# A change to a kernel

A Trainium2 kernel in raw Bass. Each change is traced through the code before it is run; then its result is given, and at the end why.

## The inputs

From the reference program:

~~~python
D_MODEL = 1024
BATCH = 1
SEQ = 256
DEPTH = 2
GRID_W = 64
NA_HEADS = 8
NA_HEAD_DIM = 64
NA_WIDTH = NA_HEADS * NA_HEAD_DIM
NA_KR_MAX = 8
NA_KW = 16
HY_WIDTH = 512
HY_SHORT = 3
HY_POS_BANDS = 16
HY_POS_DIM = 1 + 2 * HY_POS_BANDS
HY_FFN_HIDDEN = 64
HY_DECAY_TARGET = 1e-2
HY_FAST_PCT = 0.3
HY_SLOW_PCT = 1.5
HY_FILTER_SCALE = 0.03
N_BRANCHES = 2
IN_WIDTH = 3 * NA_WIDTH + 3 * HY_WIDTH + N_BRANCHES * D_MODEL
PEER_HEADS = 8
PEER_NKEYS = 128
PEER_N = PEER_NKEYS * PEER_NKEYS
PEER_DKEY = 256
PEER_TOPK = 16
PEER_CHUNK = 128
EPS = 1e-6
kernel_name = "hybrid_na_hyena_peer_encoder"
_drawn_inputs = setup_inputs
def setup_inputs(seed: int = 0) -> dict:
    key = jax.random.key(seed)
    ks = iter(jax.random.split(key, 32))
    def nrm(shape, scale):
        return jax.random.normal(next(ks), shape, jnp.float32) * scale
    return {
        "x": nrm((BATCH, SEQ, D_MODEL), 1.0),
        "norm1_g": 1.0 + nrm((DEPTH, D_MODEL), 0.02),
        "w_in": nrm((DEPTH, D_MODEL, IN_WIDTH), D_MODEL ** -0.5),
        "gate_b": nrm((DEPTH, N_BRANCHES, D_MODEL), 0.02),
        "na_q_g": 1.0 + nrm((DEPTH, NA_HEAD_DIM), 0.02),
        "na_k_g": 1.0 + nrm((DEPTH, NA_HEAD_DIM), 0.02),
        "na_rpb": nrm((DEPTH, NA_HEADS, 2 * NA_KR_MAX - 1, 2 * NA_KW - 1), 0.02),
        "hy_conv_w": nrm((DEPTH, HY_SHORT, 3 * HY_WIDTH), HY_SHORT ** -0.5),
        "hy_conv_b": nrm((DEPTH, 3 * HY_WIDTH), 0.02),
        "hy_w1": nrm((DEPTH, HY_POS_DIM, HY_FFN_HIDDEN), HY_POS_DIM ** -0.5),
        "hy_b1": nrm((DEPTH, HY_FFN_HIDDEN), 0.02),
        "hy_freq": 1.0 + nrm((DEPTH, HY_FFN_HIDDEN), 0.02),
        "hy_w2": nrm((DEPTH, HY_FFN_HIDDEN, HY_FFN_HIDDEN), HY_FFN_HIDDEN ** -0.5),
        "hy_b2": nrm((DEPTH, HY_FFN_HIDDEN), 0.02),
        "hy_w3": nrm((DEPTH, HY_FFN_HIDDEN, 2 * HY_WIDTH), HY_FILTER_SCALE * HY_FFN_HIDDEN ** -0.5),
        "hy_bias": nrm((DEPTH, HY_WIDTH), 1.0),
        "w_up_na": nrm((DEPTH, NA_WIDTH, D_MODEL), NA_WIDTH ** -0.5),
        "w_up_hy": nrm((DEPTH, HY_WIDTH, D_MODEL), HY_WIDTH ** -0.5),
        "w_out": nrm((DEPTH, D_MODEL, D_MODEL), D_MODEL ** -0.5),
        "norm2_g": 1.0 + nrm((DEPTH, D_MODEL), 0.02),
        "peer_wq": nrm((DEPTH, D_MODEL, PEER_HEADS * PEER_DKEY), D_MODEL ** -0.5),
        "peer_subkeys": nrm((DEPTH, PEER_HEADS, 2, PEER_NKEYS, PEER_DKEY // 2), (PEER_DKEY // 2) ** -0.5),
        "peer_u": nrm((DEPTH, PEER_N, D_MODEL), D_MODEL ** -0.5),
        "peer_v": nrm((DEPTH, PEER_N, D_MODEL), D_MODEL ** -0.5),
    }
def setup_inputs(seed=0):
    import zlib
    import numpy as np
    out = dict(_drawn_inputs(seed))
    spreads = {}
    factors = {'gate_b': 8.0,
     'na_q_g': 8.0,
     'na_k_g': 8.0,
     'na_rpb': 8.0,
     'hy_b1': 8.0,
     'hy_freq': 8.0,
     'hy_b2': 8.0,
     'norm2_g': 8.0,
     'peer_wq': 2.918,
     'peer_subkeys': 2.918,
     'peer_u': 3.248,
     'peer_v': 2.905}
    for name, (base, spread) in spreads.items():
        noise = np.random.default_rng([zlib.crc32(name.encode()), seed]).standard_normal(out[name].shape)
        drawn = base * np.exp(spread * noise) if base else spread * noise
        out[name] = __import__('jax').numpy.asarray(drawn.astype(out[name].dtype))
    for name, factor in factors.items():
        out[name] = (out[name] * factor).astype(out[name].dtype)
    return out
~~~

## The kernel

This version passes the check below. Parts that the changes do not touch are left out, as marked.

~~~python
import math
from contextlib import ExitStack
import numpy as np
import concourse.bass as bass
from concourse import mybir
from concourse.alu_op_type import AluOpType as ALU
P = 128
D = 1024
S = 256
DEPTH = 2
GRID_W = 64
ROWS = S // GRID_W
NH = 8
HD = 64
KR_MAX = 8
KW = 16
HW = 512
BANDS = 16
POS = 1 + 2 * BANDS
FFN = 64
PH = 8
NK = 128
TOPK = 16
EPS = 1e-6
KT = D // P
TT = S // P
RING = 4
HT = D // 2
T_QK, T_V, T_HY, T_GATE = 0, 8, 12, 24
T_UP, T_OUT, T_WQ, T_U = 40, 48, 56, 72
T_VT = T_U + NK
TILES = T_VT + NK
GROUPS = TILES // RING
AHEAD = 2
SORTED = 52
ROUTED = 60
FULL, SHORT = 3, 4
CANDS = FULL * TOPK + (TOPK - FULL) * SHORT
ONES = 8
LOW_AT = 80
PACE = 233
TOK = 4
# ... lines 43 to 50 stand in the diff
WARM = 20
F32 = mybir.dt.float32
BF16 = mybir.dt.bfloat16
F32R = mybir.dt.float32r
U32 = mybir.dt.uint32
ACT = mybir.ActivationFunctionType
AX = mybir.AxisListType.X
POOL_TILES = T_VT
LOWEST = -3.0e38
MAGIC = 1.5 * 2.0 ** 23
TWO_PI_HI = 6.28125
TWO_PI_LO = 2.0 * math.pi - TWO_PI_HI
PI_BELOW = 3.1415925
class Signal:
    def __init__(self, sem, per_layer):
        self.sem, self.per_layer = sem, per_layer
    def at(self, layer, count):
        return layer * self.per_layer + count
def encoder_kernel(nc, x_in, stream, subkeys, cols, ffn_cols, w1_in, w2_in, w3_in, skip_in, rpb_in,
                   pos_in, dft_in, decay_in, spread_in, mask_in, mats_in, iota_in, out):
    ctx = ExitStack()
    with ctx:
        def sb(name, shape, dt=F32):
            return ctx.enter_context(nc.sbuf_tensor(name, shape, dt))
        def sem(name):
            return ctx.enter_context(nc.semaphore(name))
        def sig(name, per_layer):
            return Signal(sem(name), per_layer)
        arena_at = (nc.sbuf_base + 31) // 32 * 32
        arena = sb("arena", [P, NK * S])
        ring = sb("ring", [P, RING, D])
        xT = sb("xT", [P, KT, S])
        act_parts = sb("act_parts", [P, 2, KT, S], F32R)
        act_hi, act_lo = act_parts[:, 0, :, :], act_parts[:, 1, :, :]
        w_hi = sb("w_hi", [P, 2 * AHEAD, HT], F32R)
        w_lo = sb("w_lo", [P, 2 * AHEAD, HT], F32R)
        e_hi = sb("e_hi", [P, AHEAD, S], F32R)
        e_lo = sb("e_lo", [P, AHEAD, S], F32R)
        mats = sb("mats", [P, 3, P])
        iota = sb("iota", [P, P])
        iota_k = sb("iota_k", [P, TOPK])
        eps_col = sb("eps_col", [P, 1])
        iota_t = sb("iota_t", [P, NK, 2], BF16)
        cols_sb = sb("cols_sb", [P, DEPTH, N_COLS])
        half_gate_b = sb("half_gate_b", [P, DEPTH, 16])
        v_rms = sb("v_rms", [P, 3, TT])
        norm_tmp = sb("norm_tmp", [P, 3, S])
        soft = sb("soft", [P, 2, 3, TT])
        slotT = sb("slotT", [P, 5, S], BF16)
        table_dummy = sb("table_dummy", [P, 1])
        token_col = sb("token_col", [P, 1])
        place_u = sb("place_u", [P, PH * TOPK], U32)
        weight_u = sb("weight_u", [P, PH * TOPK])
        weights_out = nc.dram_tensor("weights_out", (NK * NK * S, 1), F32, kind="Internal").ap()
# ... lines 105 to 108 left out
        bank = [ctx.enter_context(nc.psum_tensor(f"bank{i}", [P, 512], F32)) for i in range(8)]
# ... lines 110 to 143 left out
        h1, h2, arg, turns = part(61, P), part(62, P), part(63, P), part(64, P)
# ... lines 145 to 170 left out
        pick = part(112, PH * TOPK, TOPK)
        top_s = part(120, 2 * PH, TOPK)
        top_i = part(121, 2 * PH, TOPK, dt=U32)
        top_if = part(122, PH, 2, TOPK)
        place_f = part(123, PH * TOPK)
        best_i = part(123.5, PH, TOPK, dt=U32)
        rank = part(124, 2, PH * TOPK, dt=U32)
        rank_f = part(125, 2, PH * TOPK)
        best_all = part(126, TT, PH * TOPK)
        expd = part(127, TT, PH * TOPK)
# ... lines 181 to 185 left out
        iota_ps = bank[4][:, NK:NK + TOPK]
        index_ps = bank[4][:, S:2 * S].rearrange("p (h s k) -> p h s k", s=2, k=TOPK)
        second_ps = bank[5][:, 0:PH * TOPK].rearrange("p (h k) -> p h k", k=TOPK)
# ... lines 189 to 212 left out
        lo_ready = [sig(f"lo_ready{half}", TILES) for half in range(2)]
# ... lines 214 to 285 left out
        places_made = sem("places_made")
        spread_out = sem("spread_out")
# ... lines 288 to 306 left out
        def _(sp):
            def load(n, slot):
                sp.dma_start(ring[:, slot, :], stream[bass.ds(n, 1), :, :].rearrange("a p n -> (a p) n")
                             ).then_inc(ring_full[slot].sem, 16)
            def refill(turn, slot):
                for half in range(2):
                    sp.wait_ge(lo_ready[half].sem, turn * RING + (slot + 1 - RING))
                load(turn * RING + slot, slot)
            def layer_loads(l):
# ... lines 316 to 328 left out
                def taps(slot):
                    if slot == 0:
                        small(taps_in, spread, spread_in)
                    elif slot == 1:
                        small(taps_in, w3, w3_in[at].rearrange("a p b n -> (a p) b n"))
                    elif slot == 3:
                        small(taps_in, skip[0:1, :], skip_in[at, :])
                        small(taps_in, decay[:, :, :], decay_in)
                for slot in range(RING):
                    refill(l * GROUPS + 1, slot)
                    taps(slot)
                for r in range(ROWS):
                    for slot in (2 * (r % 2), 2 * (r % 2) + 1):
                        refill(l * GROUPS + 2 + r // 2, slot)
                        if slot % 2 == 0:
                            offsets(r)
                small(tables_in, mask, mask_in)
                for slot in range(RING):
                    refill(l * GROUPS + 4, slot)
                    if slot % 2 == 0:
                        two = slice(slot, slot + 2)
                        small(tables_in, dft[:, two, :, :], dft_in[:, two, :, :])
                with sp.Fori(l * GROUPS + 5, (l + 1) * GROUPS) as turn:
                    for slot in range(RING):
                        refill(turn, slot)
            def load_x(b):
                two = slice(2 * b, 2 * b + 2)
                sp.dma_start(xT[:, two, :], x_in[:, two, :]).then_inc(x_loaded[b], 16)
            def load_half(tile, half):
                columns = slice(half * HT, (half + 1) * HT)
                sp.dma_start(ring[:, tile, columns], stream[tile:tile + 1, :, columns].rearrange("a p n -> (a p) n")
                             ).then_inc((head_loaded[tile], ring_full[tile].sem)[half], 16)
            load_half(0, 0)
            load_x(0)
            load_half(1, 0)
            load_x(1)
            load_x(2)
            load_half(0, 1)
            load_x(3)
            load_half(1, 1)
            sp.dma_start(iota[:, :], iota_in).then_inc(iota_in_sbuf, 16)
            sp.dma_start(mats[:, :, :], mats_in).then_inc(mats_loaded, 16)
            load(2, 2)
            load(3, 3)
            for l in range(DEPTH):
                layer_loads(l)
                if l + 1 < DEPTH:
                    for slot in range(RING):
                        refill((l + 1) * GROUPS, slot)
            for b in range(KT // 2):
                two = slice(2 * b, 2 * b + 2)
                sp.wait_ge(x_summed.sem, x_summed.at(DEPTH - 1, b + 1))
                sp.dma_start(out[:, two, :], xT[:, two, :]).then_inc(stored, 16)
            sp.wait_ge(stored, 16 * (KT // 2))
        def low_parts(eng, l, i, tile, halves=(0, 1)):
            for half in halves:
                eng.wait_ge(hi_ready.sem, hi_ready.at(l, i * (2 * RING) + (2 * tile + half + 1)))
                part_ = 2 * (tile % AHEAD) + half
                eng.tensor_tensor(w_lo[:, part_, :], ring[:, tile % RING, half * HT:(half + 1) * HT],
                                  w_hi[:, part_, :].bitcast(F32), ALU.subtract).then_inc(lo_ready[half].sem, 1)
        @block.gpsimd
        def _(pool):
            def low_half(l, tile, half, nr):
                pool.wait_ge(hi_ready.sem, hi_ready.at(l, nr))
                part_ = 2 * (tile % AHEAD) + half
                pool.tensor_tensor(w_lo[:, part_, :], ring[:, tile % RING, half * HT:(half + 1) * HT],
                                   w_hi[:, part_, :].bitcast(F32), ALU.subtract).then_inc(lo_ready[half].sem, 1)
            def pool_layer(l):
                if l:
                    pool.wait_ge(layer_chain, l)
                for half in range(2):
                    for tile in range(AHEAD):
# ... lines 401 to 419 stand in the diff
                        "p a t -> p (a t)"), e_hi[:, n % AHEAD, :].bitcast(F32), ALU.subtract
                        ).then_inc(e_lo_ready.sem, 1)
                expert_low(0, 0)
# ... lines 423 to 439 stand in the diff
            def high_wait(l, i, tile):
                slot = ring_full[tile % RING]
                act.wait_ge(slot.sem, slot.at(l, i * 16 + 16 * (tile // RING + 1)))
                if tile >= AHEAD:
                    act.wait_ge(tile_done.sem, tile_done.at(l, i * RING + (tile + 1 - AHEAD)))
            def high_half(tile, half):
                nc.scalar.activation(w_hi[:, 2 * (tile % AHEAD) + half, :],
                                     ring[:, tile % RING, half * HT:(half + 1) * HT], ACT.Copy
                                     ).then_inc(hi_ready.sem, 1)
            def high_parts(l, i, tile):
                high_wait(l, i, tile)
                for half in range(2):
                    high_half(tile, half)
            act.dma_start(cols_sb[:, :, :], cols).then_inc(cols_in, 16)
            def act_layer(l):
                n_split = [0]
                col = cols_sb[:, l, :]
                def split_next():
                    n = n_split[0]
                    n_split[0] += 1
                    high_parts(l, 0, n)
                def link(ins):
                    steps[0] += 1
                    ins.then_inc(act_chain, 1)
                    act.wait_ge(act_chain, steps[0])
                def root(tmp, src, n, done):
                    nc.scalar.activation(tmp[0:n, 0, :], src, ACT.Sqrt, bias=eps_col[0:n, :]).then_inc(done, 1)
                def load_table(function):
                    nc.scalar.activation(table_dummy[:, :], eps_col[:, :], function)
                def tile_wait(tile):
                    assert n_split[0] == tile + AHEAD
                    split_next()
                def copy_tile(tile, m, dst):
                    tile_wait(tile)
                    nc.scalar.activation(dst, bank[m % 4][:, 0:S], ACT.Copy).then_inc(tile_copied.sem, 1)
                def raw_high(n, k, src):
                    gain = (C_G1, C_G2)[n - 1]
                    nc.scalar.activation(raw_hi[n][:, k, :], src, ACT.Copy,
                                         scale=col[:, gain + k:gain + k + 1]).then_inc(raw_hi_ready.sem, 1)
                def x_pair(b):
                    if l:
                        return delta[b][:, :]
                    return xT[:, 2 * b:2 * b + 2, :].rearrange("p a t -> p (a t)")
                def raw_high_pair(b):
                    if l:
                        act.wait_ge(x_summed.sem, x_summed.at(l - 1, b + 1))
                    else:
                        act.wait_ge(x_loaded[b], 16)
# ... lines 488 to 512 left out
                def first_half(tile):
                    slot = ring_full[tile]
                    if l:
                        act.wait_ge(slot.sem, slot.at(l, 16))
# ... lines 517 to 523 left out
                def second_half(tile):
                    if not l:
                        slot = ring_full[tile]
                        act.wait_ge(slot.sem, slot.at(l, 16))
# ... lines 528 to 530 left out
                def next_halves(tile, between):
                    slot = ring_full[tile]
                    act.wait_ge(slot.sem, slot.at(l, 16))
# ... lines 534 to 683 left out
                def query_low(w, s, first=False):
                    act.wait_ge(tile_done.sem, tile_done.at(l, w * RING + (T_WQ + s + 1)))
                    if not first:
# ... lines 687 to 701 left out
                with act.Fori(2, (T_U - T_WQ) // RING) as w:
# ... lines 703 to 710 left out
                def first_low(i, n):
                    act.wait_ge(tile_done.sem, tile_done.at(l, i * RING + (T_U + n + 1)))
                    nc.scalar.activation(first_lo[:, n % RING, :], bank[n % 4][:, S:2 * S], ACT.Copy
                                         ).then_inc(first_lo_ready.sem, 1)
                def gelu(i, n):
                    act.wait_ge(first_sum.sem, first_sum.at(l, i * RING + (n + 1)))
                    nc.scalar.activation(experts[:, bass.ds(i * RING + n, 1), :].rearrange("p a t -> p (a t)"),
                                         bank[n % 4][:, 0:S], ACT.Gelu_apprx_tanh).then_inc(gelu_done.sem, 1)
                def gelus(first, count):
                    with act.Fori(0, count // RING) as i:
                        for s in range(RING):
                            first_low(i, first + s)
                            high_parts(l, i, T_U + first + s + AHEAD)
                            gelu(i, first + s - 2)
                def expert_high(i, n):
                    nc.scalar.activation(e_hi[:, n % AHEAD, :], experts[:, bass.ds(i * RING + n, 1), :].rearrange(
                        "p a t -> p (a t)"), ACT.Copy).then_inc(e_hi_ready.sem, 1)
                def late_gelu(i, n, to=fresh):
                    act.wait_ge(tile_done.sem, tile_done.at(l, i * RING + (T_U + ROUTED + n + 1)))
                    nc.scalar.activation(u_lo[:, n % 2, :], bank[n % 2][:, S:2 * S], ACT.Copy
                                         ).then_inc(u_lo_ready.sem, 1)
                    high_parts(l, i, T_U + ROUTED + n + AHEAD)
# ... lines 733 to 738 left out
                for n in range(RING):
                    first_low(0, n)
                    high_parts(l, 0, T_U + n + AHEAD)
# ... lines 742 to 744 left out
                for n in range(SORTED - 2 * RING, SORTED):
                    first_low(0, n)
                    high_parts(l, 0, T_U + n + AHEAD)
# ... lines 748 to 761 left out
                with act.Fori(0, TGROUPS // RING) as i:
# ... lines 763 to 770 left out
                def v_parts(i, n):
                    act.wait_ge(tile_done.sem, tile_done.at(l, i * RING + (T_VT + n + 1)))
                    expert_high(i, n + AHEAD)
                    high_parts(l, i, T_VT + n + AHEAD)
# ... lines 775 to 778 left out
                with act.Fori(0, NK // RING - 2) as i:
# ... lines 780 to 803 left out
        def _(dve):
# ... lines 805 to 808 left out
            def dve_layer(l):
# ... lines 810 to 814 left out
                def refine(tmp, src, t, y, n):
                    y0 = tmp[0:n, 1, :]
                    link(V.reciprocal(y0, tmp[0:n, 0, :]))
                    link(V.scalar_tensor_tensor(t, src, EPS, y0, ALU.add, ALU.mult))
                    link(V.scalar_tensor_tensor(t, t, -0.5, y0, ALU.mult, ALU.mult))
                    return V.scalar_tensor_tensor(y, t, 1.5, y0, ALU.add, ALU.mult)
# ... lines 821 to 825 left out
                def add_squares(nr, total, squares):
# ... lines 827 to 829 left out
                    else:
                        dve.wait_ge(sq_used.sem, sq_used.at(l, nr))
                        ins = V.tensor_tensor(total, total, squares, ALU.add)
# ... lines 833 to 873 left out
                def sine_argument(n, b):
                    dve.wait_ge(ffn_done.sem, ffn_done.at(l, n))
                    link(V.tensor_scalar(arg, bank[5][:, 0:P], ffn_col[:, b:b + 1], ffn_col[:, 1:2],
                                         ALU.add, ALU.mult))
                    link(V.tensor_scalar(turns, arg, 1.0 / (2.0 * math.pi), MAGIC, ALU.mult, ALU.add))
                    link(V.tensor_scalar(turns, turns, MAGIC, None, ALU.subtract))
                    link(V.scalar_tensor_tensor(arg, turns, -TWO_PI_HI, arg, ALU.mult, ALU.add))
                    link(V.scalar_tensor_tensor(arg, turns, -TWO_PI_LO, arg, ALU.mult, ALU.add))
# ... lines 882 to 888 left out
                def add_delta(b, dst):
                    dve.wait_ge(delta_done.sem, delta_done.at(l - 1, b + 1))
                    V.tensor_tensor(dst, delta[b][:, :], x_pair(b), ALU.add).then_inc(x_summed.sem, 1)
# ... lines 892 to 921 left out
                V.tensor_tensor(norm_tmp[:, 1, :], norm_tmp[:, 0, :], norm_tmp[:, 1, :], ALU.add
# ... lines 923 to 927 left out
                link(V.scalar_tensor_tensor(v_tmp_ps, v_ms_ps, EPS, v_rms[:, 1, :], ALU.add, ALU.mult))
                link(V.scalar_tensor_tensor(v_tmp_ps, v_tmp_ps, -0.5, v_rms[:, 1, :], ALU.mult, ALU.mult))
                V.scalar_tensor_tensor(v_rms[:, 2, :], v_tmp_ps, 1.5, v_rms[:, 1, :], ALU.add, ALU.mult
# ... lines 931 to 939 left out
                if l == 0:
                    dve.wait_ge(iota_in_sbuf, 16)
                    V.tensor_copy(iota_k[:, :], iota[:, 0:TOPK])
# ... lines 943 to 958 left out
                V.tensor_tensor(w3_sd[:, 0, :], w3[:, 0, :], w3[:, 1, :], ALU.add)
# ... lines 960 to 963 left out
                for n in range(4):
# ... lines 965 to 967 left out
                    if n == 0:
                        link(ins)
                        ins = V.tensor_tensor(filters[0:1, 0, 0, :], filters[0:1, 0, 0, :],
                                              skip[0:1, :], ALU.add)
# ... lines 972 to 975 left out
                for h in range(NH):
                    ins = V.tensor_tensor(bias[:, h, :, :], bias[:, h, :, :],
                                          mask_ps.unsqueeze(1).to_broadcast([P, TT, S]), ALU.add)
                ins.then_inc(bias_ready.sem, 1)
                dve.wait_ge(bias_ready.sem, bias_ready.at(l, 1))
                for ri in range(2):
# ... lines 982 to 984 left out
                    V.tensor_tensor(spectrum[:, ri, 0, :], even, odd, ALU.add)
                    first, second = (odd, even) if ri else (even, odd)
                    V.tensor_tensor(spectrum[:, ri, 1, :], first, second, ALU.subtract).then_inc(spec_ready.sem, 1)
                def conv(n):
                    dve.wait_ge(tile_copied.sem, tile_copied.at(l, 8 + n + 1))
                    w = C_CW + 3 * n
                    link(V.tensor_scalar(u[:, n, :], u_pad[:, n, 1:S + 1], col[:, w + 1:w + 2],
                                         col[:, C_CB + n:C_CB + n + 1], ALU.mult, ALU.add))
                    link(V.scalar_tensor_tensor(u[:, n, :], u_pad[:, n, 0:S], col[:, w:w + 1], u[:, n, :],
                                                ALU.mult, ALU.add))
                    link(V.scalar_tensor_tensor(u[:, n, :], u_pad[:, n, 2:S + 2], col[:, w + 2:w + 3], u[:, n, :],
                                                ALU.mult, ALU.add))
                def head_scores(h):
                    dve.wait_ge(scores_done.sem, scores_done.at(l, h + 1))
                    link(V.scalar_tensor_tensor(scores[:, h % 2, :, :].rearrange("p a t -> p (a t)"),
                                                bank[4 + h % 2][:, :], HD ** -0.5,
                                                bias[:, h, :, :].rearrange("p a t -> p (a t)"),
                                                ALU.mult, ALU.add))
# ... lines 1003 to 1038 left out
                def mixed_halves(ri):
                    dve.wait_ge(z_even_kept.sem, z_even_kept.at(l, ri + 1))
                    dve.wait_ge(zf_done.sem, zf_done.at(l, 2 * ri + 2))
                    first, second = bank[4 + 2 * ri][:, :], bank[5 + 2 * ri][:, :]
                    link(V.tensor_tensor(first, z_even[:, ri, :], second, ALU.add))
# ... lines 1044 to 1052 left out
                def times_spectrum(f, re_out, im_out):
# ... lines 1054 to 1057 left out
                    link(V.tensor_tensor(im_out, prod[:, f, 1, :], im, ALU.add))
                def fold_spectrum():
                    for ri in range(2):
                        first, second = prod[:, 0, ri, :], bank[5 + 2 * ri][:, :]
                        V.tensor_tensor(spec_y[:, ri, ri, :], first, second, ALU.add)
                        ins = V.tensor_tensor(spec_y[:, ri, 1 - ri, :], first, second, ALU.subtract)
# ... lines 1064 to 1073 left out
                def gated_attention(m):
                    up_product(m)
                    V.scalar_tensor_tensor(merged[:, m, :], gates[:, m, :], 1.0, bank[m % 4][:, 0:S],
                                           ALU.add, ALU.mult).then_inc(up_used.sem, 1)
                def gated_sum(m):
                    up_product(8 + m)
                    top = bank[m % 4][:, S:2 * S]
                    link(V.scalar_tensor_tensor(top, gates[:, 8 + m, :], 1.0, bank[m % 4][:, 0:S],
                                                ALU.add, ALU.mult))
                    V.tensor_tensor(top, top, merged[:, m, :], ALU.add).then_inc(merged_sum.sem, 1)
# ... lines 1084 to 1124 left out
                for m in range(8):
                    dve.wait_ge(tile_done.sem, tile_done.at(l, T_OUT + m + 1))
                    mid = bank[4 + m % 4][:, 0:S]
                    V.scalar_tensor_tensor(mid, mid, 0.5, xT[:, m, :], ALU.mult, ALU.add
# ... lines 1129 to 1134 left out
                def add_query(w, s):
                    dve.wait_ge(q_lo_ready.sem, q_lo_ready.at(l, w * RING + (s + 1)))
                    q_ps = bank[s % 4][:, 0:S]
                    V.tensor_tensor(q_ps, q_ps, q_lo[:, s % 2, :], ALU.add).then_inc(q_sum.sem, 1)
                def scale_queries(w, s):
                    add_query(w, s)
                    dve.wait_ge(q_sum.sem, q_sum.at(l, w * RING + (s + 1)))
                    V.tensor_tensor(q2T[:, bass.ds(w * RING + s, 1), :].rearrange("p a t -> p (a t)"),
# ... lines 1143 to 1147 left out
                with dve.Fori(2, (T_U - T_WQ) // RING) as w:
# ... lines 1149 to 1152 left out
                def sum_first():
# ... lines 1154 to 1157 left out
                    V.tensor_tensor(u_ps, u_ps, first_lo[:, n % RING, :], ALU.add).then_inc(first_sum.sem, 1)
# ... lines 1159 to 1164 left out
                for tt in range(TT):
# ... lines 1166 to 1180 left out
                    for a0, a1, n, at in ((0, FULL, TOPK, 0), (FULL, TOPK, SHORT, FULL * TOPK)):
                        grid = [P, PH, a1 - a0, n]
                        link(V.tensor_tensor(cand[:, :, at:at + (a1 - a0) * n].rearrange("p h (a b) -> p h a b", b=n),
                                             sides[:, :, 0, a0:a1].unsqueeze(3).to_broadcast(grid),
                                             second_ps[:, :, 0:n].unsqueeze(2).to_broadcast(grid), ALU.add))
                    worked(150, before_exp)
                    for h in range(PH):
                        c, rest = cand[:, h, :], cand_rest[:, h, :]
                        b0, b1 = (best_all[:, tt, h * TOPK + 8 * j:h * TOPK + 8 * j + 8] for j in range(2))
                        link(V.max(b0, c))
                        V.max_index(best_i[:, h, 0:8], b0, c)
                        link(V.match_replace(rest, b0, c, LOWEST))
                        link(V.max(b1, rest))
                        link(V.max_index(best_i[:, h, 8:16], b1, rest))
                        worked(145, before_exp)
                    flat_i = best_i[:, :, :].rearrange("p h k -> p (h k)")
                    V.tensor_scalar(rank[:, 0, :], flat_i, 4, None, ALU.logical_shift_right)
                    link(V.tensor_scalar(rank[:, 1, :], flat_i, 2, None, ALU.logical_shift_right))
                    V.tensor_copy(place_f[:, :], flat_i)
                    link(V.tensor_copy(rank_f[:, :, :], rank[:, :, :]))
                    first_of, second_of = rank_f[:, 0, :], rank_f[:, 1, :]
                    short_at = float(FULL * TOPK - FULL * SHORT)
                    link(V.scalar_tensor_tensor(first_of, second_of, -short_at / SHORT, first_of, ALU.add, ALU.max))
                    link(V.tensor_scalar(second_of_ps, first_of, -float(SHORT), -short_at, ALU.mult, ALU.add))
                    link(V.scalar_tensor_tensor(second_of_ps, first_of, -float(TOPK), second_of_ps,
                                                ALU.mult, ALU.max))
                    link(V.tensor_tensor(second_of, second_of_ps, place_f[:, :], ALU.add))
                    link(V.tensor_copy(index_ps.rearrange("p h s k -> p (h s) k"), top_i[:, :, :]))
                    worked(450, before_exp)
                    wide = [P, PH, TOPK, TOPK]
                    for side in range(2):
                        shape3 = [P, PH * TOPK, TOPK]
                        link(V.tensor_tensor(pick[:, :, :], rank_f[:, side, :].unsqueeze(2).to_broadcast(shape3),
                                             iota_ps.unsqueeze(1).to_broadcast(shape3), ALU.is_equal))
                        worked(232, before_exp)
                        pick4 = pick[:, :, :].rearrange("p (h k) a -> p h k a", h=PH)
                        link(V.tensor_tensor(pick4, pick4,
                                             index_ps[:, :, side, :].unsqueeze(2).to_broadcast(wide), ALU.mult))
                        worked(232, before_exp)
                        link(V.tensor_reduce(slots[:, tt, side, :], pick[:, :, :], AX, ALU.add))
                        worked(232, before_exp)
                best_v = best_all[:, :, :].rearrange("p t (h k) -> p (t h) k", k=TOPK)
                expd_v = expd[:, :, :].rearrange("p t (h k) -> p (t h) k", k=TOPK)
                shape = [P, TT * PH, TOPK]
                V.tensor_tensor(expd_v, best_v, best_v[:, :, 0:1].to_broadcast(shape), ALU.subtract
                                ).then_inc(best_ready.sem, 1)
                while summed[0] < before_exp + 1:
                    sum_first()
                pending[0] = 0
                dve.wait_ge(expd_ready.sem, expd_ready.at(l, 1))
                den = top_if[:, :, :, :].rearrange("p a b c -> p (a b c)")
                link(V.tensor_reduce(den[:, 0:16], expd_v, AX, ALU.add))
                link(V.reciprocal(den[:, 16:32], den[:, 0:16]))
                for tt in range(TT):
                    ins = V.tensor_tensor(slots[:, tt, 2, :].rearrange("p (h k) -> p h k", k=TOPK),
                                          expd[:, tt, :].rearrange("p (h k) -> p h k", k=TOPK),
                                          den[:, 16 + 8 * tt:24 + 8 * tt].unsqueeze(2).to_broadcast([P, PH, TOPK]),
                                          ALU.mult)
                ins.then_inc(slots_ready.sem, 1)
# ... lines 1240 to 1247 stand in the diff
                                                ALU.mult, ALU.add))
                    link(V.tensor_scalar(flat, flat, float(S), token_col[:, 0:1], ALU.mult, ALU.add))
                    V.tensor_copy(weight_u[:, :], slots[:, 0, 2, :])
                    V.tensor_copy(place_u[:, :], flat).then_inc(places_made, 1)
                def ones(j0, j1, at_most):
                    link(V.memset(experts[:, j0:j1, :], 1.0))
                    worked(27 * (j1 - j0), at_most)
                for j0 in range(ROUTED, LOW_AT, ONES):
                    ones(j0, min(j0 + ONES, LOW_AT), SORTED)
                while summed[0] < SORTED:
                    sum_first()
                pending[0] = 0
                for tt in range(TT):
                    dve.wait_ge(slotT_done.sem, slotT_done.at(l, tt + 1))
                    cols_ = slice(tt * P, (tt + 1) * P)
                    src = bank[6 + tt][:, 0:3 * P].rearrange("p (c t) -> p c t", c=3)
                    rest = bank[6 + tt][:, 3 * P:4 * P]
                    link(V.tensor_copy(slotT[:, 0:3, cols_], src))
                    link(V.tensor_tensor(rest, src[:, 2, :], slotT[:, 2, cols_], ALU.subtract))
                    link(V.tensor_copy(slotT[:, 3, cols_], rest))
                    link(V.tensor_tensor(rest, rest, slotT[:, 3, cols_], ALU.subtract))
                    ins = V.tensor_copy(slotT[:, 4, cols_], rest)
                    link(ins)
                    worked(220, ROUTED)
                link(V.tensor_scalar(weight_ps.bitcast(U32), slotT[:, 2:5, :].rearrange("p c t -> p (c t)").bitcast(U32),
                                     0, None, ALU.bitwise_or))
                V.drain().then_inc(route_done.sem, 1)
                if l:
                    spread_places()
                worked(80, ROUTED)
                for j0 in range(LOW_AT + RING, NK, ONES):
                    ones(j0, min(j0 + ONES, NK), ROUTED)
                def one_hots(i, n):
                    def pair_tokens(c, a, count):
                        return slotT[:, c, bass.ds(i * (RING * TOK) + (n * TOK + 2 * a), count)]
                    def over_keys(c):
                        return pair_tokens(c, 0, TOK).rearrange("p (a t) -> p a t", t=2).unsqueeze(2).to_broadcast(
                            [P, PAIRS, NK, 2])
                    def pair_weights(a):
                        words = weight_ps.rearrange("p (c w) -> p c w", c=3)
                        return words[:, :, bass.ds(i * (RING * PAIRS) + (n * PAIRS + a), 1)].bitcast(BF16)
                    keys = keys_ps.bitcast(BF16).rearrange("p (k t) -> p k t", t=2).unsqueeze(1).to_broadcast(
                        [P, PAIRS, NK, 2])
                    if n:
                        dve.wait_ge(onehot_ready.sem, onehot_ready.at(l, i * RING + n))
                    V.tensor_tensor(onehot_j[:, :, :, :], keys, over_keys(1), ALU.is_equal
                                    ).then_inc(onehot_j_made.sem, 1)
                    V.tensor_tensor(onehot_i[:, n % 2, :, :, :], keys, over_keys(0), ALU.is_equal)
# ... lines 1296 to 1301 left out
                    ins.then_inc(onehot_ready.sem, 1)
                def weight_experts(i, n):
                    dve.wait_ge(g_done.sem, g_done.at(l, i * RING + (n + 1)))
                    dve.wait_ge(late_stored.sem, late_stored.at(l, i * RING + (n - n % 2 + 1)))
                    tokens = bass.ds(i * (RING * TOK) + n * TOK, TOK)
                    w = experts[:, :, tokens]
                    V.tensor_tensor(w, w, bank[2 + n % 2][:, :].rearrange("p (t j) -> p j t", t=TOK),
                                    ALU.mult).then_inc(g_used.sem, 1)
                def add_parts(i, n):
                    dve.wait_ge(u_lo_ready.sem, u_lo_ready.at(l, i * RING + (n + 1)))
                    u_ps = bank[n % 2][:, 0:S]
                    V.tensor_tensor(u_ps, u_ps, u_lo[:, n % 2, :], ALU.add).then_inc(u_sum.sem, 1)
                def store_late(i, n, source=fresh):
                    dve.wait_ge(gelu_done.sem, gelu_done.at(l, i * RING + (ROUTED + n + 1)))
                    w = experts[:, bass.ds(i * RING + (ROUTED + n), 1), :].rearrange("p a t -> p (a t)")
                    V.tensor_tensor(w, w, source[n % 2], ALU.mult).then_inc(late_stored.sem, 1)
                def two_groups(i, n, more):
                    weight_experts(i, n)
                    weight_experts(i, n + 1)
                    dve.wait_ge(g_used.sem, g_used.at(l, i * RING + (n + 2)))
                    store_late(i, n + 1)
                    if more:
                        one_hots(i, n + 2)
                    add_parts(i, n + 2)
                    if more:
                        one_hots(i, n + 3)
                    store_late(i, n + 2)
                    add_parts(i, n + 3)
                one_hots(0, 0)
                worked(170, ROUTED)
                one_hots(0, 1)
                while summed[0] < ROUTED:
                    sum_first()
                dve.wait_ge(first_sum.sem, first_sum.at(l, ROUTED))
                link(V.memset(experts[:, LOW_AT:LOW_AT + RING, :], 1.0))
                dve.wait_ge(gelu_done.sem, gelu_done.at(l, ROUTED))
                add_parts(0, 0)
                store_late(0, 0)
                add_parts(0, 1)
                with dve.Fori(0, TGROUPS // RING - 1) as i:
                    for n in (0, 2):
                        two_groups(i, n, True)
                two_groups(0, TGROUPS - 4, True)
                two_groups(0, TGROUPS - 2, False)
                store_late(0, LATE - 3)
                for n in range(LATE - AHEAD, LATE):
                    add_parts(0, n)
                    if n == LATE - AHEAD:
                        dve.wait_ge(lo_ready[0].sem, lo_ready[0].at(l, POOL_TILES))
                    low_parts(V, l, 0, POOL_TILES + n - (LATE - AHEAD), [0])
# ... lines 1352 to 1360 stand in the diff
        @block.tensor
        def _(pe):
            T = nc.tensor
            def pe_layer(l):
                def parts_ready(i, tile, half):
                    pe.wait_ge(lo_ready[half].sem, lo_ready[half].at(l, i * RING + (tile + 1)))
                def weights(part_, tile, k):
                    return part_[:, 2 * (tile % AHEAD) + k // 4, (k % 4) * P:(k % 4 + 1) * P]
                def product(out_, tile, j, k, start, stop, parts=(act_hi, act_lo)):
                    hi, lo = parts
                    T.matmul(out_, weights(w_hi, tile, j), hi[:, k, :], start=start, stop=False,
                             skip_group_check=True)
                    T.matmul(out_, weights(w_hi, tile, j), lo[:, k, :], start=False, stop=False,
                             skip_group_check=True)
                    return T.matmul(out_, weights(w_lo, tile, j), hi[:, k, :], start=False, stop=stop,
                                    skip_group_check=True)
                def raw_parts(n):
                    return raw_hi[n], raw_lo[n]
                def contract(out_, i, tile, wait=None, parts=(act_hi, act_lo)):
                    for k in range(KT):
                        if k % 4 == 0:
                            parts_ready(i, tile, k // 4)
                        if wait is not None:
                            wait(k)
                        ins = product(out_, tile, k, k, k == 0, k == KT - 1, parts)
                    return ins
                def wide_tile(out_, i, tile, both, wait=None):
                    for k in range(KT):
                        if k % 4 == 0:
                            parts_ready(i, tile, k // 4)
                        if wait is not None:
                            wait(k)
                        T.matmul(out_[:, 0:2 * S], weights(w_hi, tile, k), both[:, :, k, :],
                                 start=(k == 0), stop=False, skip_group_check=True)
                        ins = T.matmul(out_[:, 0:S], weights(w_lo, tile, k), both[:, 0, k, :],
                                       start=False, stop=(k == KT - 1), skip_group_check=True)
                    ins.then_inc(tile_done.sem, 1)
                def trunk_part(n):
                    def wait(k):
                        pe.wait_ge(raw_ready.sem, raw_ready.at(l, (n - 1) * KT + k + 1))
                    return wait
                def project(tile, m, wait=None, parts=(act_hi, act_lo)):
                    if m >= 4:
                        pe.wait_ge(tile_copied.sem, tile_copied.at(l, m - 3))
                    contract(bank[m % 4][:, 0:S], 0, tile, wait=wait, parts=parts).then_inc(tile_done.sem, 1)
                def mean_square(n):
                    pe.wait_ge(sum_ready.sem, sum_ready.at(l, n))
                    if n == 1:
# ... lines 1409 to 1570 left out
                def up(n, wait=None):
                    for j in (0, 1):
# ... lines 1573 to 1578 left out
                        for k in range(4):
                            if wait is not None:
                                wait(k)
                            first, parts = (0, (attn_hi, attn_lo)) if n < 4 else (4, (act_hi, act_lo))
                            ins = product(bank[m % 4][:, 0:S], T_UP + n, 4 * j + k, first + k, k == 0, k == 3,
# ... lines 1584 to 1621 left out
                with pe.Fori(1, (T_U - T_WQ) // RING) as w:
# ... lines 1623 to 1637 left out
                def u_tile(i, s, first):
                    if first + s >= 4:
                        pe.wait_ge(gelu_done.sem, gelu_done.at(l, i * RING + (first + s - 3)))
                    wide_tile(bank[s % 4], i, T_U + first + s, both_acts)
                def late_tile(i, n):
                    pe.wait_ge(gelu_done.sem, gelu_done.at(l, i * RING + (ROUTED + n - (3 if n < AHEAD else 1))))
                    wide_tile(bank[n % 2], i, T_U + ROUTED + n, both_acts)
# ... lines 1645 to 1651 left out
                def v_tile(i, n):
                    first = i is None and n == 0
                    i = 0 if i is None else i
                    pe.wait_ge(e_lo_ready.sem, e_lo_ready.at(l, i * RING + (n + 1)))
                    for half in range(2):
                        parts_ready(i, T_VT + n, half)
                        if first and half:
                            pe.wait_ge(late_stored.sem, late_stored.at(l, LATE - AHEAD))
                        ins = v_half(n, half, first, False)
# ... lines 1661 to 1664 left out
                with pe.Fori(0, SORTED // RING - 1) as i:
# ... lines 1666 to 1672 left out
                with pe.Fori(0, (ROUTED - SORTED) // RING) as i:
# ... lines 1674 to 1678 left out
                with pe.Fori(0, TGROUPS // RING) as i:
# ... lines 1680 to 1689 left out
                with pe.Fori(0, NK // RING - 2) as i:
# ... lines 1691 to 1698 left out
            def v_half(n, half, first, last):
                part_ = 2 * (n % AHEAD) + half
                for tt in range(TT):
                    tokens = slice(tt * P, (tt + 1) * P)
                    for w_, e_ in ((w_hi, e_hi), (w_lo, e_hi), (w_hi, e_lo)):
                        ins = T.matmul(bank[4 + 2 * half + tt][:, :], e_[:, n % AHEAD, tokens], w_[:, part_, :],
                                       start=first and w_ is w_hi and e_ is e_hi, stop=last and e_ is e_lo,
# ... lines 1706 to 1709 left out
            def v_last(l, n, half):
                if half == 0:
                    pe.wait_ge(e_lo_ready.sem, e_lo_ready.at(l, n + 1))
                pe.wait_ge(lo_ready[half].sem, lo_ready[half].at(l, T_VT + n + 1))
# ... lines 1714 to 1750 left out
def constants():
# ... lines 1752 to 1755 left out
    pos = np.concatenate([t, np.cos(f * w), -np.sin(f * w)], axis=-1).astype(f32)
# ... lines 1757 to 1777 left out
    mats = np.stack([np.eye(P), np.full((P, P), 1.0 / D), heads], axis=1).astype(f32)
# ... lines 1779 to 1796 left out
def kernel(**inputs):
# ... lines 1798 to 1806 left out
    def twice(v):
        return np.concatenate([v, v], axis=1)
    gate_b = a["gate_b"].reshape(DEPTH, 2 * D)
    taps = a["hy_conv_w"].reshape(DEPTH, 3, 12, P).transpose(0, 3, 2, 1).reshape(DEPTH, P, 36)
    cols = np.concatenate([
        column(a["norm1_g"]), column(a["norm2_g"]), column(gate_b),
        np.tile(a["na_q_g"], (1, 2))[:, :, None], np.tile(a["na_k_g"], (1, 2))[:, :, None],
        taps, column(a["hy_conv_b"])], axis=2)
# ... lines 1815 to 1818 left out
    rpb = np.stack([rpb[:, :, :, ROWS - 1 - r:2 * ROWS - 1 - r] for r in range(ROWS)], axis=1)
    arrays = {
        "x_in": a["x"][0].T.reshape(KT, P, S).transpose(1, 0, 2),
        "stream": np.concatenate(tiles, axis=0),
        "subkeys": a["peer_subkeys"].reshape(DEPTH, 2 * PH, NK, P).transpose(0, 3, 1, 2),
        "cols": cols.transpose(1, 0, 2),
        "ffn_cols": twice(np.stack([a["hy_b1"], a["hy_freq"], a["hy_b2"]], axis=2)),
# ... lines 1826 to 1837 left out
~~~

## The check

Each version is built for the chip and then run in the instruction-level simulator with its race detector on. The run must end, and the outputs must be finite and agree with the reference within bounds. A version can fail by a data race, a semaphore race, a deadlock, NaN or inf, wrong values, a read of memory that it has not written, or a refusal by the build. The simulator fills memory that was never written with NaN and refuses most reads of bytes that still belong to an earlier tile. The race detector takes semaphore waits and drains, with what follows from them, as order. Queue order serves between TensorE's matmuls and transposes, except in the row-tile case below; on another engine it does not order a compute instruction's write after an earlier compute instruction's read, whatever the distance. It also counts as data races, when nothing orders them, two engines on one PSUM bank and 32-partition quadrant, reads included; two matmuls from different row tiles of one tiling mode into one bank and quadrant; and two Pool instructions in which different Q7 cores both read or both write the same 16 partitions, the cores being counted from each operand's start partition. A wait on an engine's compute instruction covers its earlier compute instructions. Most reads of SBUF or PSUM bytes last written under another tensor's name are refused, padding included.

## Change 1, to the kernel above

~~~diff
--- before.py
+++ after.py
@@ -43,8 +43,7 @@
 PAIRS = TOK // 2
 TGROUPS = S // TOK
 LATE = NK - ROUTED
-SPREAD_AT = 92
-SPREAD_TILES = 32
+SPREAD_AT, SPREAD_END = 40, 76
 C_G1, C_G2, C_GB, C_QG, C_KG, C_CW, C_CB = 0, 8, 16, 32, 33, 34, 70
 N_COLS = 82
 QUAD = P // 4
@@ -401,19 +400,9 @@
                         low_half(l, tile, half, AHEAD * half + tile + 1)
                 for tile in range(AHEAD, RING):
                     low_parts(pool, l, 0, tile)
-                first_turns = POOL_TILES // RING if l == 0 else (T_U + SPREAD_AT) // RING
-                with pool.Fori(1, first_turns) as i:
+                with pool.Fori(1, POOL_TILES // RING) as i:
                     for s in range(RING):
                         low_parts(pool, l, i, s)
-                if l:
-                    pool.wait_ge(places_made, 1)
-                    for n in range(T_U + SPREAD_AT, POOL_TILES):
-                        low_parts(pool, l, 0, n)
-                        if n % 2 == 0:
-                            slot = (n - T_U - SPREAD_AT) // 2
-                            pool.indirect_dma_start(
-                                weights_out, bass.IndirectOffsetOnAxis(ap=place_u[:, slot:slot + 1], axis=0),
-                                weight_u[:, slot:slot + 1], None).then_inc(spread_out, 16)
                 def expert_low(i, n):
                     pool.wait_ge(e_hi_ready.sem, e_hi_ready.at(l, i * RING + (n + 1)))
                     pool.tensor_tensor(e_lo[:, n % AHEAD, :], experts[:, bass.ds(i * RING + n, 1), :].rearrange(
@@ -423,17 +412,29 @@
                 expert_low(0, 1)
                 low_parts(pool, l, 0, T_VT, [1])
                 low_parts(pool, l, 0, T_VT + 1, [1])
-                def v_low(i, n):
-                    expert_low(i, n + AHEAD)
-                    low_parts(pool, l, i, T_VT + n + AHEAD, [1])
-                with pool.Fori(0, NK // RING - 1) as i:
-                    for s in range(RING):
-                        v_low(i, s)
+                def expert_lows(first, turns):
+                    with pool.Fori(0, turns) as i:
+                        for s in range(RING):
+                            expert_low(i, first + s)
+                def spread_slot(slot, add):
+                    pool.indirect_dma_start(
+                        weights_out, bass.IndirectOffsetOnAxis(ap=place_u[:, slot:slot + 1], axis=0),
+                        weight_u[:, slot:slot + 1], None, compute_op=ALU.add if add else ALU.bypass
+                        ).then_inc(spread_out, 16)
+                if l == 0:
+                    expert_lows(AHEAD, NK // RING - 1)
+                else:
+                    expert_lows(AHEAD, SPREAD_AT // RING)
+                    pool.wait_ge(places_made, 1)
+                    for n in range(SPREAD_AT, SPREAD_END):
+                        expert_low(0, n + AHEAD)
+                        spread_slot(n - SPREAD_AT, n % 2)
+                    expert_lows(SPREAD_END + AHEAD, (NK - SPREAD_END) // RING - 1)
                 for n in range(NK - RING, NK - AHEAD):
-                    v_low(0, n)
+                    expert_low(0, n + AHEAD)
             for l in range(DEPTH):
                 pool_layer(l)
-            pool.wait_ge(spread_out, 16 * ((NK - SPREAD_AT) // 2))
+            pool.wait_ge(spread_out, 16 * (SPREAD_END - SPREAD_AT))
         @block.scalar
         def _(act):
             steps = [0]
@@ -1240,8 +1241,8 @@
                 dve.wait_ge(slots_ready.sem, slots_ready.at(l, 1))
                 worked(250, SORTED)
                 def spread_places():
+                    rest_ps = bank[6][:, 3 * P:4 * P]
                     flat = top_if[:, :, :, :].rearrange("p a b c -> p (a b c)")[:, 0:PH * TOPK]
-                    rest_ps = bank[6][:, 3 * P:4 * P]
                     link(V.tensor_tensor(rest_ps, identity, iota[:, :], ALU.mult))
                     link(V.tensor_reduce(token_col[:, :], rest_ps, AX, ALU.add))
                     link(V.scalar_tensor_tensor(flat, slots[:, 0, 1, :], float(NK), slots[:, 0, 0, :],
@@ -1352,9 +1353,9 @@
                     store_late(0, n, last_fresh)
                 with dve.Fori(0, NK // RING - 1) as i:
                     for s in range(RING):
-                        low_parts(V, l, i, T_VT + s + AHEAD, [0])
+                        low_parts(V, l, i, T_VT + s + AHEAD)
                 for n in range(TILES - RING + AHEAD, TILES):
-                    low_parts(V, l, 0, n, [0])
+                    low_parts(V, l, 0, n)
                 V.drain().then_inc(layer_chain, 1)
             for l in range(DEPTH + 1):
                 dve_layer(l)
~~~

### Trace

1. The diff, hunk by hunk.
 - Constants: `SPREAD_AT` 92 becomes 40, `SPREAD_TILES` goes, `SPREAD_END = 76` arrives.
 - Pool, u phase: `first_turns` goes. Both layers now run `pool.Fori(1, POOL_TILES // RING)`. The `places_made` wait and the scatters leave this place.
 - Pool, v phase: `v_low` (an `expert_low` plus `low_parts(..., [1])`) is replaced by `expert_lows`, touching only `e_lo`, `e_hi`, `experts`, `e_hi_ready` and `e_lo_ready`. In layer 1, 36 scatters from `weight_u` through `place_u` into `weights_out` go between them, odd ones with `ALU.add`. The final `spread_out` wait becomes 16 * 36.
 - DVE, routing: `rest_ps` is named one line earlier, which changes no instruction.
 - DVE, v phase: `low_parts(V, ..., [0])` becomes both halves, so DVE also writes odd `w_lo` parts and increments `lo_ready[1]`.

2. Constants first. T_U = 72, NK = 128, so T_VT = 200 = POOL_TILES and TILES = 328. The Pool u loop runs i = 1..49, s = 0..3, tiles 4..199. With tiles 0 to 3 before it, that is 200 increments of each `lo_ready` half per layer, as in the old layer 0. The old layer 1 reached the same tiles with `range(T_U + SPREAD_AT, POOL_TILES)`, so no tile is lost.

3. Is every expert lowered once on Pool? `expert_low(0, 0)` and `(0, 1)` come first. Layer 0: `expert_lows(2, 31)` gives 2..125, and the last loop, n = 124 and 125, gives 126 and 127. Layer 1: `expert_lows(2, 10)` gives 2..41; the spread loop, n = 40..75, gives 42..77; `expert_lows(78, 12)` gives 78..125; then 126 and 127. That is 128 in each layer, each waiting `hi` at its own `i * RING + (n + 1)`. The slot `n % AHEAD` has first = 2 or 78, both even, so parity is kept.

4. Is every v tile lowered in both halves? Tiles 200 and 201: half 0 by DVE through `low_parts(V, l, 0, POOL_TILES + n - (LATE - AHEAD), [0])`, half 1 by Pool through `low_parts(pool, l, 0, T_VT, [1])` and the next line. Then DVE: i = 0..30, s = 0..3 gives tiles 202..325, and `range(TILES - RING + AHEAD, TILES)` gives 326 and 327. Each half gets 328 increments per layer, which matches `sig(..., TILES)`. The totals close.

5. The totals close, but who increments `lo_ready[1]` has changed. Before, Pool alone raised it. Now Pool raises it to 201 (tile 200) and 202 (tile 201), and DVE from 203 on (tile 202). For `lo_ready[0]` the same change of engine is preceded by `dve.wait_ge(lo_ready[0].sem, lo_ready[0].at(l, POOL_TILES))`. Question: what orders DVE's first increment of `lo_ready[1]` after Pool's last one?

6. DVE's path to it: the lines between the `[0]` lowering and the new loop are printed (`store_late(0, n, last_fresh)`, then `with dve.Fori`), and none waits on `lo_ready[1]`. For tile 202, half 1, `low_parts` waits `hi_ready` at 2 * 202 + 2 = 406. ACT raises it in `high_parts` for tile 202, whose `high_wait` asks `tile_done` for 202 + 1 - 2 = 201, that is tile 200 finished.

7. What does tile 200 prove? `v_tile(None, 0)` waits `e_lo_ready` at 1, `lo_ready[0]` and `lo_ready[1]` at 201, and `late_stored`. So Pool's lowering of tile 200 half 1 has completed. Pool's lowering of tile 201 half 1 is the next Pool instruction, and neither this chain nor `e_lo_ready` at 1 covers it. `late_stored` counts DVE's own work. ACT's part of tile 201 (hi_ready 404) precedes 406, but that only permits Pool's instruction; it does not show that it ran.

8. Following it through: `lo_ready[1]` stands at 201. PE's next wait, `parts_ready` for tile 201 half 1, asks 202. Two increments can meet it: Pool's for tile 201 and DVE's for tile 202 half 1, on different engines with no order between them. If DVE's lands first, PE reads `w_lo[:, 3, :]` while Pool may still be writing it. SP's refill of tile 201's ring slot, which waits for the same value, could overwrite `ring` under Pool's read. The Trainium skill's overview says that the engines run in parallel and synchronize only through semaphores, so a usual lead of Pool is not order. This is a semaphore race, in layer 0 already.

9. Other places on the DVE side. `w_lo` part 1 was written by Pool for tile 200, read by PE, then written by DVE for tile 202: `tile_done` 201 orders both. For tile 203 DVE writes part 3; `hi_ready` 408 needs `tile_done` 202, hence PE's read of tile 201. That is ordered only if PE's wait really meant Pool's increment, so it hangs on step 8. At the layer's end, `V.drain().then_inc(layer_chain, 1)` and Pool's `wait_ge(layer_chain, l)` close the return of `lo_ready[1]` to Pool.

10. The scatters: `place_u` and `weight_u` are written by DVE before `places_made`, and `V.tensor_copy(place_u...)`, the later of the two, carries the increment. Columns 0..35 are inside 128. Thirty-six DMAs at 16 give 576, which is the final wait. Odd slots accumulate: the Trainium skill's DMA page allows accumulation on the GpSimd path, but says that such a DMA reads its destination first. `weights_out` is `Internal`, and no printed line fills it; lines 105 to 108 are left out. That could be a read of unwritten DRAM, and it first comes in layer 1 at n = 41. Nothing printed reads `weights_out` back.

11. Could a deadlock come first? Pool no longer lowers v weights, so its `places_made` wait only holds up `e_lo`; DVE increments `places_made` in the routing stage, before the v loop, without needing these experts. No cycle shows.

12. Weighing: step 8 is missing order that exists on every schedule, reached in layer 0 at tile 201. The possible unwritten read in step 10 is later and rests on unseen lines. The forecast is a semaphore race on `lo_ready[1]`, where Pool's last increment and DVE's first are not ordered.

Verdict before the run: it fails with a semaphore race (chance of passing: 6 in 100).

### Result

The version failed with a semaphore race.

~~~text
SemaphoreRace: DVE (I-4612) increments semaphore 121:lo_ready1 from 202 to 203 and is not ordered after SP (I-11693)'s wait for it >= 202, which can be met by Pool (I-383) (incremented it to 202) and also by this update: on hardware the wait may pass after either.
~~~

## Trying a fix

Step 8 found this fault. `lo_ready1` is `lo_ready[1]`: Pool's 202 is tile 201, DVE's 203 is tile 202, and the wait for 202 is SP's refill. DVE must first wait for 202, directly before its loop.

~~~diff
--- before.py
+++ after.py
@@ -1352,4 +1352,5 @@
                     low_parts(V, l, 0, POOL_TILES + n - (LATE - AHEAD), [0])
                     store_late(0, n, last_fresh)
+                dve.wait_ge(lo_ready[1].sem, lo_ready[1].at(l, POOL_TILES + AHEAD))
                 with dve.Fori(0, NK // RING - 1) as i:
                     for s in range(RING):
~~~

The wait puts every DVE increment of `lo_ready[1]` after Pool's 202, the increment that the waits of SP and PE count. Pool reaches 202 without any v product from DVE, so no cycle is visible, and `layer_chain` covers the return to Pool. The counts stay the same. The main risk is layer 1's scatters: the odd ones accumulate into `weights_out`, which may be unwritten there, and nothing orders them behind earlier scatters. Chance of passing: 62 in 100.

The patched version failed with a data race.

~~~text
RaceCondition: Single-core race (core 0)
READ(weights_out) without proper synchronization with prior op WRITE(weights_out) that updates spread_out to 16, but this READ only waited on spread_out >= 0. Both are SDMA packets (numbered per (queue, engine) ring, over the whole run, in the order their producers registered them): prior is packet #0 on SWDGE queue 0 (qPoolDynamic) engine 3; current is packet #21 on SWDGE queue 0 (qPoolDynamic) engine 3: same ring (engine 3), but no packet from #0 up to (not including) #21 carries DMB, and a bit on the later packet itself orders nothing before it. Remedy: DMB on the earlier packet (or one bet [cut]
[cut]
~~~

### A second try, on top of the first

The first fault is gone; one that it hid now shows. A scatter reads `weights_out` while an earlier scatter's write, packet #0 on engine 3, may be unfinished. Only odd slots read it: `spread_slot(n - SPREAD_AT, n % 2)` selects `ALU.add`, and an accumulate reads its destination. Two heads may pick one expert for one token, so two slots can name one row. Queue order does not help: in one ring a read after an earlier write is unordered. The reader waited for only `spread_out` >= 0, since the sole wait on it stands after all layers. A repair makes Pool wait, before each slot, for all earlier scatters: 16 * slot. Waiting at even slots too keeps a plain write from passing an accumulate's write. The message's end is cut.

~~~diff
--- before.py
+++ after.py
@@ -418,4 +418,6 @@
                             expert_low(i, first + s)
                 def spread_slot(slot, add):
+                    if slot:
+                        pool.wait_ge(spread_out, 16 * slot)
                     pool.indirect_dma_start(
                         weights_out, bass.IndirectOffsetOnAxis(ap=place_u[:, slot:slot + 1], axis=0),
~~~

Before slot k exactly k scatters were issued, at 16 each, so 16 * k means that all have landed, and one is in flight at a time. The final 576 is unchanged, and a DMA waits for no expert, so no cycle arises. The remaining risk is the accumulate onto rows that no printed line fills. The run reached packet #21 without a refusal there, which makes it less likely but does not exclude it. Chance of passing: 77 in 100.

The patched version passed the check.

The run confirms that both waits close the reported races; it was not run on a chip. The wait before each slot orders more than needed: the 16 slots of one head pick different experts, so only scatters of different heads can meet, and the patch also gives up the overlap within a head. The alternation `n % 2` still needs mending: odd slots add onto rows that no printed line fills, and even slots from 16 on overwrite an earlier head's value where both name the same row.

## Why change 1 failed

An increment that a wait did not count, but that could meet it in place of one that it counted, must be ordered after that wait or after the increments that it counted; the first message applies this rule. Before the change, Pool alone raised `lo_ready[1]`. The original's scatters were all plain, so none read `weights_out`; an accumulate needs the earlier writes to its rows complete. On a chip, SP could overwrite `ring` under Pool's read, and an addition could be lost.

The trace in hindsight. The forecast was right for the first run. Steps 5 to 8 decided it; 201, 202, 203, 404 and 406 recount correctly, and step 8 names the SP refill that the message reports.

Step 10 is false in "Nothing printed reads `weights_out` back": the 18 odd slots with `compute_op=ALU.add` read their destination. It notes that read but never asks what orders it after the earlier scatters, and so misses the second race. Its doubt about unwritten rows rests on left-out lines; the patched version still accumulates, and passed.

Step 7's call `v_tile(None, 0)` is not printed, so that call was guessed. Step 11 is too broad in "Pool no longer lowers v weights": as step 4 says, Pool still lowers half 1 of tiles 200 and 201, but it does so before its `places_made` wait, so the step's conclusion stands.

To carry over. When a change moves a counter's increments to a second engine partway through, check that the new engine's increments are ordered after the old engine's last one, or after every wait that they could meet in its place; the completion of an earlier item need not show either. When it makes a DMA accumulate, check what orders its read after the earlier writes to the same rows.
